# A change to a kernel

A Trainium2 kernel in raw Bass. Each change is traced through the code before it is run; then its result is given, and at the end why.

## The inputs

From the reference program:

~~~python
D_MODEL = 1024
BATCH = 1
SEQ = 256
DEPTH = 2
N_A = DEPTH // 2
N_B = DEPTH - N_A
GLA_HEADS = 4
GLA_DK = (D_MODEL // 2) // GLA_HEADS
GLA_DV = D_MODEL // GLA_HEADS
GLA_GATE_RANK = 16
GLA_TAU = 16.0
GLA_CHUNK = 64
GLA_COLS = (GLA_HEADS * GLA_DK, GLA_HEADS * GLA_DK, GLA_HEADS * GLA_DV, GLA_HEADS * GLA_DV, GLA_GATE_RANK)
GLA_SPLITS = list(np.cumsum(GLA_COLS)[:-1].tolist())
GLA_IN = int(sum(GLA_COLS))
DIFF_HEADS = 8
DIFF_DH = 64
DIFF_VD = 2 * DIFF_DH
Q_BLOCK = 128
MLP_HIDDEN = 4 * D_MODEL
NORM_EPS = 1e-6
DEPTH_2 = 1
MEM_LEN = 256
EPS = 1e-6
NEG_INF = -1e30
CONV_DIM = D_MODEL
CONV_KERNEL = 31
SSD_INNER = 2 * D_MODEL
SSD_HEAD_DIM = 64
SSD_HEADS = SSD_INNER // SSD_HEAD_DIM
SSD_GROUPS = 4
SSD_STATE = 128
SSD_CONV = 4
SSD_CHUNK = 128
SSD_XBC = SSD_INNER + 2 * SSD_GROUPS * SSD_STATE
ATTN_HEADS = 16
ATTN_KV_HEADS = 4
ATTN_HEAD_DIM = 64
ATTN_DIM = ATTN_HEADS * ATTN_HEAD_DIM
ATTN_KV_DIM = ATTN_KV_HEADS * ATTN_HEAD_DIM
ATTN_WINDOW = 128
def setup_inputs(seed=0):
    out = dict(first_inputs(seed))
    for name, value in second_inputs(seed + 1).items():
        if name != "x":
            out[name + "_2"] = value
    return out
def setup_inputs(seed=0):
    import zlib
    import numpy as np
    out = dict(_drawn_inputs(seed))
    spreads = {}
    factors = {'a_head_norm': 4.422,
     'kv_norm': 6.182,
     'k_norm': 8.0,
     'b_norm': 8.0,
     'b_q_norm': 8.0,
     'b_lambda': 8.0,
     'b_head_norm': 7.392,
     'rel_table_2': 8.0,
     'norm_mix_2': 8.0,
     'gate_bias_2': 8.0,
     'conv_dw_b_2': 8.0,
     'conv_ln_g_2': 8.0,
     'conv_ln_b_2': 25.029,
     'ssd_conv_b_2': 8.0,
     'ssd_D_2': 64.0,
     'ssd_norm_g_2': 8.0,
     'attn_q_norm_2': 8.0,
     'attn_k_norm_2': 8.0,
     'attn_sinks_2': 33.061,
     'norm_xattn_2': 8.0,
     'norm_mem_2': 8.0,
     'xattn_q_norm_2': 8.0,
     'xattn_k_norm_2': 8.0,
     'norm_mlp_2': 6.603}
    for name, (base, spread) in spreads.items():
        noise = np.random.default_rng([zlib.crc32(name.encode()), seed]).standard_normal(out[name].shape)
        drawn = base * np.exp(spread * noise) if base else spread * noise
        out[name] = __import__('jax').numpy.asarray(drawn.astype(out[name].dtype))
    for name, factor in factors.items():
        out[name] = (out[name] * factor).astype(out[name].dtype)
    return out
~~~

## The kernel

This version passes the check below. Parts that the changes do not touch are left out, as marked.

~~~python
from contextlib import ExitStack
import numpy as np
import concourse.bass as bass
from concourse import mybir
F32 = mybir.dt.float32
F32R = mybir.dt.float32r
BF16 = mybir.dt.bfloat16
ALU = mybir.AluOpType
ACT = mybir.ActivationFunctionType
AX = mybir.AxisListType
P = 128
D = 1024
T = 256
KC = D // P
NT = T // P
EPS = 1e-6
NEG = -1e30
GLA_HEADS, GLA_RANK, GLA_TAU = 4, 16, 16.0
DIFF_HEADS, DIFF_DH = 8, 64
LAMBDA_INIT = 0.8 - 0.6 * float(np.exp(-0.3))
TAPS, SSD_TAPS = 31, 4
SSD_HEADS, SSD_GROUPS = 32, 4
SWA_HEADS, SWA_KV, SWA_DH = 16, 4, 64
SWA_PAIRS = SWA_HEADS // 2
X_HEADS = 4
HID_GROUPS = 4
BAND = 3 * P
def region():
    def xbc(g):
        return [("xbc", 4 * g + k) for k in range(4)] + [("xbc", 16 + g), ("xbc", 20 + g)]
    def zs(g):
        return [("z", 4 * g + k) for k in range(4)]
    x, z = xbc(0), zs(0)
    out = x[0:2] + z[0:1] + x[2:4] + z[1:2] + x[4:6] + z[2:4]
    for g in range(3):
        x, gates = xbc(g + 1), [("gate", KC * g + n) for n in range(KC)]
        out += x + gates + zs(g + 1)
    return out + [("k", 0), ("k", 1), ("v", 0), ("v", 1)] + [("q", n) for n in range(8)]
REGION = region()
R_LEAD, R_GROUP, R_END = 10, 18, 76
# ... lines 41 to 46 stand in the diff
         xd=(2, 3), sc=(4, 5, 9, 10), combine=(9, 13), norm=8),
    dict(cb=0, quad=(1, 3, 8, 12), turn=(2, 3), y=(6, 7, 13, 14), sums=(11, 17), exp=(1, 3, 11, 12), eb=(7, 14), squares=(9, 16),
         xd=(2, 3), sc=(4, 5, 12, 13), combine=(8, 15), norm=5),
)
LN_MEAN, LN_VAR = 1, 5
NORM_SLOTS = list(range(10, 20))
def taps_of(chunks):
    pairs = [chunks[i:i + 2] for i in range(0, len(chunks), 2)]
    return [(i, k) for pair in pairs for k in range(TAPS) for i in pair]
DVE_TAPS, POOL_TAPS = taps_of([6, 7]), taps_of([0, 1, 2, 3, 4, 5])
PAIR_ADDS = TAPS - 1
DOWN = [[(k, n) for k in (j // 2 * 2, j // 2 * 2 + 1) for n in range(j % 2 * 4, j % 2 * 4 + 4)] for j in range(4)]
DOWN += [[(k, n) for n in (2 * p, 2 * p + 1) for k in range(4, 8)] for p in range(4)]
DIFF_OUT = [[(k, n) for k in (j // 2 * 2, j // 2 * 2 + 1) for n in range(j % 2 * 4, j % 2 * 4 + 4)] for j in range(6)]
DIFF_OUT += [[(k, n) for p in pairs for k in (6, 7) for n in (2 * p, 2 * p + 1)] for pairs in ((0, 1), (2, 3))]
HN_K, HN_Q = 2 * DIFF_HEADS, 2 * DIFF_HEADS + 2
PRODUCTS = 3
POOL_SQUARES = 2 * (KC - 2) - 1
C_QK, C_GG, C_GV, C_GO, C_M0 = 0, 8, 16, 24, 32
C_DK, C_DVQ, C_DO, C_M1 = 96, 104, 120, 128
C_CONV, C_R, C_CO, C_Y0, C_Y1 = 192, 208, 284, 292, 300
C_XK, C_XV, C_YC, C_MIX, C_XQ, C_XO, C_M2 = 308, 316, 324, 332, 340, 348, 356
CHUNKS = 420
SLABS = CHUNKS // 2
XA_GLA, XA_MLP0, XA_DIFF, XA_MLP1, XA_MIX, XA_CONV, XA_Y1, XA_SWA, XA_XQ, XA_MLP2 = range(10)
XB_GLA, XB_MLP0, XB_DQ, XB_DO, XB_MLP1, XB_NORM, XB_Y0, XB_MEM, XB_MIX, XB_XO, XB_MLP2 = 0, 1, 5, 6, 7, 11, 12, 13, 14, 15, 16
RING = 4
AHEAD = 3
HI_SLOTS = 4
BANKS = 4
DIFF_BANK = 4
DVQ_AHEAD = 6
DIFF_OPERAND_AT = {8: 0, 9: 1, 10: 2, 11: 3, 12: 4, 14: 5}
DIFF_FILL_AT = {10: 0, 11: 1, 12: 2, 14: 3}
Q_AT = [i for i in range(2 * DIFF_HEADS) if i % 4 < 2]
SWA_BANK = 4
S_Y0, S_Y1, S_XK, S_XV, S_END = 8, 16, 24, 32, 40
S_GROUP3 = R_END - R_LEAD - 3 * R_GROUP
NORMED = [s for s in range(R_END) if REGION[s][0] in ("k", "q")]
S_STATS = 21
S_DUP = (5, 6)
# ... lines 88 to 94 left out
PARAMS = [
    ("a_norm", 8), ("a_head_norm", 2), ("kv_norm", 8), ("b_norm", 8), ("mlp_norm0", 8), ("mlp_norm1", 8),
    ("k_norm", 1), ("b_q_norm", 1), ("b_head_norm", 1), ("norm_mix", 8), ("conv_b", 8), ("ln_g", 8), ("ln_b", 8),
    ("conv_w", KC * TAPS), ("ssd_conv_b", 24), ("ssd_conv_w", 24 * SSD_TAPS), ("ssd_D", 16), ("ssd_norm", 16),
# ... lines 99 to 115 left out
def program(nc, w_d, par_d, con_d, gm_d, x_d, mem_d, band_d, out_d):
    ctx = ExitStack()
    with ctx:
        def sb(name, shape, dt=F32):
            return ctx.enter_context(nc.sbuf_tensor(name, shape, dt))
        def sem(name):
            return ctx.enter_context(nc.semaphore(name))
        raw = sb("raw", [P, RING, 2, D])
        w_hi = sb("w_hi", [P, HI_SLOTS, KC, P], F32R)
        w_lo = sb("w_lo", [P, HI_SLOTS, KC, P], BF16)
# ... lines 126 to 147 left out
        class XSet:
            def __init__(self, name):
# ... lines 150 to 152 left out
                self.hi_done, self.lo_done, self.bf_done = sem(name + "_hi_done"), sem(name + "_lo_done"), sem(name + "_bf_done")
# ... lines 154 to 223 left out
        s_bc = cut(2, T)
        s_z_at = cut.at
        s_z = cut(4, T)
        PADW = TAPS - 1 + T
        c_in_at = cut.at
        c_in = cut(KC, PADW)
        c_out = cut(KC, T)
        s_tmp = cut(2, T)
        s_prod = cut(2, T)
        temps_at = cut.at
        s_xd2 = cut(512)
        s_xd = cut(NT, 512)
        s_e_at = cut.at
        s_e = cut(2, 4 * P)
        s_sc = cut(2, 4 * P)
        s_cb = cut(3, P)
        s_off = cut(2, P)
        s_sq = cut(2, T)
        s_eb = rstd_mem[:].rearrange("p (a b) -> p a b", a=2)
        s_rg = sumsq
        c_tmp = Cut(s_e_at)(2, T)
        c_prod = (hn_rb, hn_sqb, s_prod)
        c_sq = (hn_sqb[:, 0], hn_sqb[:, 1], hn_rb[:, 0], hn_rb[:, 1], s_prod[:, 0], s_prod[:, 1], sqtmp[:], lnt[:, 0])
        w_k2, w_v, w_q = s_tmp, Cut(s_bc_at)(NT, 256), Cut(c_in_at)(8, T)
        cut = Cut(temps_at)
        w_kd = cut(SWA_KV, T)
        w_bias = cut(2, 2, T)
        w_p = cut(2, 2, T + 1)
        w_pt = cut(2, 2, T)
        w_st = cut(2, 8)
        x_rk = cut(2, T)
        w_o = c_out
        x_sq = Cut(s_z_at)(2, 2, T)
        x_mem = x_k = Cut(s_x_at)(KC, T)
        x_v = Cut(s_x_at + KC * T)(NT, D)
        x_q = Cut(gate_b_at)(KC, T)
        cut = Cut(gate_c_at)
        x_p = cut(2, 2, T)
        x_pt = cut(2, 2, T)
        x_st = Cut(0)(2, 8)
# ... lines 264 to 269 stand in the diff
        split_hi, split_lo = sem("split_hi"), sem("split_lo")
        par_done, con_done, mask_done, mem_in = [sem(n) for n in ("par_done", "con_done", "mask_done", "mem_in")]
        norm_in, in_done = sem("norm_in"), [sem("in_done0"), sem("in_done1")]
        set_done, bf_set, pad_set = sem("set_done"), sem("bf_set"), sem("pad_set")
        sq_step = sem("sq_step")
        stat_mm, ln_done, rstd_done = sem("stat_mm"), sem("ln_done"), sem("rstd_done")
        sq_done = sem("sq_done")
        hn_sq, hn_mm, hn_ln, hn_r, hn_out = [sem("hn_" + n) for n in ("sq", "mm", "ln", "r", "out")]
        out_done = sem("out_done")
        band_set, band_mm, band_out, band_in = sem("band_set"), sem("band_mm"), sem("band_out"), [sem("band_in0"), sem("band_in1")]
        dve_step = sem("dve_step")
        act_step = sem("act_step")
        ga = {n: sem("g_" + n) for n in ("z", "zs", "logit", "abs", "sp", "la", "d", "e", "qk", "s", "m", "silu",
                                         "c", "x", "o", "sq", "og", "n", "r", "on")}
        da = {n: sem("d_" + n) for n in ("s", "max", "p", "a", "t", "at", "o", "sq", "n", "r", "on", "lam", "lame", "half")}
        ca = {n: sem("c_" + n) for n in ("sig", "in", "tap", "prod", "add", "mean", "xc", "sq", "var", "r", "norm", "silu")}
        sa = {n: sem("s_" + n) for n in ("tap", "silu", "z", "dtf", "dts", "dt", "dtx", "dta", "dte", "da", "cs", "bias", "x", "xd", "cb", "cbs", "c", "e",
                                         "sc", "y", "yd", "sq", "n", "r", "on", "eb", "nx", "gb")}
        merged_done = sem("merged_done")
        gate_done = sem("gate_done")
        wa = {n: sem("w_" + n) for n in ("dup", "kd", "s", "ss", "max", "m", "p", "r", "t", "pt", "o", "out")}
        xa = {n: sem("x_" + n) for n in ("sq", "mm", "r", "out", "s", "max", "p", "n", "t", "pt", "o")}
        block = ctx.enter_context(nc.Block())
        def stat_rstd(bank=6):
            return ps[:, bank, 0:T]
        def stat_tok(bank=6):
            return ps[:, bank, T:T + NT]
        def down_sums(n):
            return ps[:, 4 + n // 2, n % 2 * T:(n % 2 + 1) * T]
        def down_pair(p):
            return ps[:, 4 + p, :].rearrange("p (n t) -> p n t", n=2)
        def gate_sums(n):
            return ps[:, n // 2, n % 2 * T:(n % 2 + 1) * T]
        def gate_pair(p):
            return ps[:, p, :].rearrange("p (n t) -> p n t", n=2)
        def diff_sums(n):
            return gate_sums(n)
        def gla_out(h):
            return ps[:, (2, 2, 4, 6)[h], :]
        def gla_sums(h):
# ... lines 310 to 325 left out
        def _(sp):
# ... lines 327 to 329 left out
            for s in range(RING):
                sp.dma_start(raw[:, s].rearrange("p a b -> p (a b)"), w_d[s]).then_inc(slab_in[s], 16)
# ... lines 332 to 337 left out
            def slab(s, i):
                sp.wait_ge(hi_done, 2 * (s - RING) + 2)
                sp.wait_ge(lo_done, 2 * (s - RING) + 2)
                sp.dma_start(raw[:, i].rearrange("p a b -> p (a b)"),
                             w_d[bass.ds(s, 1)].rearrange("o p a -> p (o a)")).then_inc(slab_in[i], 16)
            with sp.Fori(1, SLABS // RING) as r:
                for i in range(RING):
                    slab(RING * r + i, i)
            for s in range(SLABS // RING * RING, SLABS):
                slab(s, s % RING)
        @block.tensor
        def _(pe):
# ... lines 350 to 353 left out
            def chunk_hi(c, j, X, build, banks=BANKS):
                s, bank = j % HI_SLOTS, j % banks
                pe.wait_ge(hi_done, c + 1)
                if not isinstance(c, int) or c >= banks:
                    pe.wait_ge(bank_free, c - banks + 1)
                for k in range(KC):
                    if build is not None:
                        pe.wait_ge(X.lo_done, KC * build + k + 1)
                    mm(ps[:, bank, 0:T], w_hi[:, s, k], X.hi[:, k], start=k == 0, stop=False)
                    mm(ps[:, bank, 0:T], w_hi[:, s, k], X.lo[:, k], start=False, stop=False)
            def chunk_rest(c, j, X, build, banks=BANKS):
                s, bank = j % HI_SLOTS, j % banks
                pe.wait_ge(lo_done, c + 1)
                for k in range(KC):
                    if build is not None:
                        pe.wait_ge(X.bf_done, KC * build + k + 1)
                    last = mm(ps[:, bank, 0:T], w_lo[:, s, k], X.bf[:, k], start=False, stop=k == KC - 1)
                last.then_inc(gemm_done, 1)
            def opening_chunk(c, j, X, build, evicted):
                s, bank, late = j % HI_SLOTS, j % BANKS, (6, 7)
                to = ps[:, bank, 0:T]
                def products(ks):
                    for k in ks:
                        pe.wait_ge(X.lo_done, KC * build + k + 1)
                        mm(to, w_hi[:, s, k], X.hi[:, k], start=k == 0, stop=False)
                        mm(to, w_hi[:, s, k], X.lo[:, k], start=False, stop=False)
                def rests(ks):
                    for k in ks:
                        pe.wait_ge(X.bf_done, KC * build + k + 1)
                        last = mm(to, w_lo[:, s, k], X.bf[:, k], start=False, stop=k == KC - 1)
                    return last
                pe.wait_ge(hi_done, c + 1)
                pe.wait_ge(bank_free, evicted)
                products(range(6))
                pe.wait_ge(lo_done, c + 1)
# ... lines 389 to 391 left out
            def token_half(c, X, build, banks=BANKS):
                t = c % 2
                first, bank = c - t, c % banks
                s = slice(first % HI_SLOTS, first % HI_SLOTS + 2)
                at = slice(t * P, (t + 1) * P)
                pe.wait_ge(hi_done, first + 2)
                pe.wait_ge(lo_done, first + 2)
                pe.wait_ge(bank_free, c - banks + 1)
                if build is not None:
                    pe.wait_ge(X.bf_done, KC * build + KC)
                    pe.wait_ge(X.lo_done, KC * build + KC)
                to = ps[:, bank, 0:T].rearrange("p (s n) -> p s n", s=2)
                for k in range(KC):
                    mm(to, X.hi[:, k, at], w_hi[:, s, k], start=k == 0, stop=False)
                    mm(to, X.lo[:, k, at], w_hi[:, s, k], start=False, stop=False)
                for k in range(KC):
                    last = mm(to, X.bf[:, k, at], w_lo[:, s, k], start=False, stop=k == KC - 1)
# ... lines 409 to 412 left out
            def square_chunk(c, slot, j, X, build, sums, first, last):
                s, ready = slot % HI_SLOTS, {0: (0, 1), 2: (2, 3), 4: (4, 5, 6, 7)}.get(j, ())
                pe.wait_ge(hi_done, c + 1)
                for i, (k, n) in enumerate(DOWN[j]):
                    if k in ready and n == DOWN[j][0][1]:
                        pe.wait_ge(X.lo_done, KC * build + k + 1)
                    opens = first and k == 0 and n % 2 == 0
                    mm(sums(n), w_hi[:, s, i], X.hi[:, k], start=opens, stop=False)
                    mm(sums(n), w_hi[:, s, i], X.lo[:, k], start=False, stop=False)
                pe.wait_ge(lo_done, c + 1)
                for i, (k, n) in enumerate(DOWN[j]):
                    if k in ready and n == DOWN[j][0][1]:
                        pe.wait_ge(X.bf_done, KC * build + k + 1)
                    done = mm(sums(n), w_lo[:, s, i], X.bf[:, k], start=False, stop=last and (k, n) == DOWN[j][-1] and j >= 4)
# ... lines 427 to 591 left out
            def v_or_q(i):
# ... lines 593 to 598 left out
                if i - 1 in Q_AT:
                    head_sums(DIFF_HEADS + Q_AT.index(i - 1))
# ... lines 601 to 616 left out
            def out_squares(j):
                c, order = C_DO + j, DIFF_OUT[j]
                s = c % HI_SLOTS
                parts = [order] if j < 6 else [order[0:4], order[4:8]]
                pe.wait_ge(hi_done, c + 1)
                for i, part in enumerate(parts):
                    for a, (k, n) in enumerate(part, len(part) * i):
                        pe.wait_ge(XB.lo_done, KC * XB_DO + k + 1)
                        mm(diff_sums(n), w_hi[:, s, a], XB.hi[:, k], start=k == 0 and n % 2 == 0, stop=False)
                        mm(diff_sums(n), w_hi[:, s, a], XB.lo[:, k], start=False, stop=False)
                    pe.wait_ge(lo_done, c + 1)
                    for a, (k, n) in enumerate(part, len(part) * i):
                        pe.wait_ge(XB.bf_done, KC * XB_DO + k + 1)
                        last = mm(diff_sums(n), w_lo[:, s, a], XB.bf[:, k], start=False, stop=k == KC - 1 and n % 2 == 1)
# ... lines 631 to 680 left out
            chunk(C_CONV + 2, C_CONV + 2, XA, None)
            pe.wait_ge(sa["dts"], 1)
            for t in range(NT):
                last = nc.tensor.transpose(ps[:, 5, t * SSD_HEADS:(t + 1) * SSD_HEADS], dt_rows[:, t * P:(t + 1) * P],
                                           ident[0:SSD_HEADS, 0:SSD_HEADS])
            last.then_inc(sa["dt"], 1)
            chunks(C_CONV + 3, 5, XA, None)
            for c0 in (C_CONV + 8,):
                with pe.Fori(0, 1) as r:
                    for j in range(8):
                        chunk(c0 + 8 * r + j, c0 + j, XA, None)
            def region_chunk(s):
                c, bank = C_R + s, R_BANKS[s % 3]
                kind, n = REGION[s]
                tokens = kind == "v"
                first = c - n if tokens else c
                pe.wait_ge(hi_done, first + 2 if tokens else c + 1)
                if tokens:
                    pe.wait_ge(lo_done, first + 2)
                if s < 3:
                    pe.wait_ge(bank_free, C_CONV + (14, 14, 16)[s])
                else:
                    pe.wait_ge(freed[R_BANKS.index(bank)], s // 3)
                if tokens:
                    pair = slice(first % HI_SLOTS, first % HI_SLOTS + 2)
                    at = slice(n * P, (n + 1) * P)
                    to = ps[:, bank, 0:T].rearrange("p (s n) -> p s n", s=2)
                    for k in range(KC):
                        mm(to, XB.hi[:, k, at], w_hi[:, pair, k], start=k == 0, stop=False)
                        mm(to, XB.lo[:, k, at], w_hi[:, pair, k], start=False, stop=False)
                    for k in range(KC):
                        last = mm(to, XB.bf[:, k, at], w_lo[:, pair, k], start=False, stop=k == KC - 1)
                    if n == 0:
                        last.then_inc(token_done, 1)
                    else:
                        last.then_inc(gemm_done, 2)
                    return
                if s == 0:
                    pe.wait_ge(XB.lo_done, KC * XB_NORM + KC)
                    pe.wait_ge(XB.bf_done, KC * XB_NORM + KC)
# ... lines 721 to 727 stand in the diff
            da_m = s_small[:, 6]
            def running_sums():
                pe.wait_ge(sa["da"], 1)
                for t in range(NT):
                    at = slice(t * SSD_HEADS, (t + 1) * SSD_HEADS)
                    mm(ps[:, 4, 128 + t * SSD_HEADS:128 + (t + 1) * SSD_HEADS], upto_m, da_m[:, at], start=True, stop=True)
                last = mm(ps[:, 4, 256:256 + SSD_HEADS], ones[:], da_m[:, 0:SSD_HEADS], start=True, stop=True)
                last.then_inc(sa["cs"], 1)
            def ssd_cb(g):
                pe.wait_ge(sa["silu"], 6 * g + 6)
                if g:
                    pe.wait_ge(sa["e"], 4 * g)
                for i, (s, l) in enumerate(((0, 0), (1, 1), (0, 1))):
                    last = mm(ps[:, 5, i * P:(i + 1) * P], s_bc[:, 0, s * P:(s + 1) * P], s_bc[:, 1, l * P:(l + 1) * P], start=True, stop=True)
                last.then_inc(sa["cb"], 1)
            def ssd_turn(g, t):
                if t:
                    pe.wait_ge(sa["xd"], 3 * g + 1)
                elif g:
                    pe.wait_ge(sa["r"], g)
                else:
                    pe.wait_ge(sa["bias"], 1)
                for k in range(4):
                    last = nc.tensor.transpose(ps[:, 4, k * P:(k + 1) * P], s_x[:, 4 * g + k, t * P:(t + 1) * P], ident)
                last.then_inc(sa["x"], 1)
            def ssd_quad(g, q, t):
                n = (2 * g + q) * NT + t
                if q or t:
                    pe.wait_ge(sa["e"], n)
                else:
                    pe.wait_ge(sa["cbs"], g + 1)
                for i in range(4):
                    h = t * SSD_HEADS + 8 * g + 4 * q + i
                    mm(ps[:, 5, i * P:(i + 1) * P], da_m[:, h:h + 1].to_broadcast([P, P]), upto_m, start=i == 0, stop=False)
                last = mm(ps[:, 5, :].rearrange("p (h l) -> p h l", h=4), later_b[:], ident_b[:].unsqueeze(1).to_broadcast([P, 4, P]),
                          start=False, stop=True)
                last.then_inc(sa["c"], 1)
            def ssd_y(g, q, t):
                n = (2 * g + q) * NT + t
# ... lines 767 to 807 left out
            def norm_sums(i):
                if i in NORM_SLOTS:
                    k = NORM_SLOTS.index(i)
# ... lines 811 to 815 left out
            for s in range(R_END):
                g, i = (s - R_LEAD) // R_GROUP, (s - R_LEAD) % R_GROUP
# ... lines 818 to 821 left out
                if (g, i) == (3, LN_MEAN):
                    pe.wait_ge(ca["tap"], len(DVE_TAPS))
                    pe.wait_ge(ca["add"], len(POOL_TAPS) // 2 // TAPS * PAIR_ADDS)
# ... lines 825 to 846 left out
            def duplicate(pair):
                if pair == 0:
# ... lines 849 to 852 left out
                for g in range(2):
                    for i in range(2):
                        last = mm(ps[64 * i:64 * i + 64, 6, g * T:(g + 1) * T], ident[:, 64 * g:64 * g + 64], w_k2[:, pair], start=True, stop=True)
                last.then_inc(wa["dup"], 1)
            def s_chunk(m):
                ssd_step(3, S_GROUP3 + m)
                if m in S_DUP:
                    duplicate(S_DUP.index(m))
# ... lines 861 to 939 left out
            def x_values(h):
                pe.wait_ge(xa["pt"], h + 1)
                if h >= 2:
                    pe.wait_ge(XB.lo_done, KC * XB_XO + 2 * h - 2)
# ... lines 944 to 979 left out
        def _(act):
# ... lines 981 to 988 left out
            def cut_hi(c, j):
                if isinstance(c, int) and c >= CHUNKS:
                    return
                if j % 2 == 0:
                    if isinstance(c, int):
                        act.wait_ge(slab_in[j // 2 % RING], 16 * (c // 2 // RING + 1))
                    else:
                        act.wait_ge(slab_in[j // 2 % RING], 2 * (c - j % 8) + 16)
                if not isinstance(c, int) or c >= HI_SLOTS:
                    act.wait_ge(gemm_done, c - HI_SLOTS + 1)
                nc.scalar.copy(w_hi[:, j % HI_SLOTS].rearrange("p k n -> p (k n)"),
                               raw[:, j // 2 % RING, j % 2]).then_inc(hi_done, 1)
            def operand(X, build, k, src, gain=None):
                if gain is None:
                    nc.scalar.copy(X.hi[:, k], src).then_inc(X.hi_done, 1)
                    nc.scalar.copy(X.bf[:, k], src).then_inc(X.bf_done, 1)
                else:
                    A(X.hi[:, k], src, ACT.Copy, scale=gain).then_inc(X.hi_done, 1)
# ... lines 1007 to 1027 left out
            def residual(c0, X, build, gain):
                cut_hi(c0 + AHEAD, c0 + AHEAD)
                for n in range(8):
                    if n < 7:
                        cut_hi(c0 + n + 1 + AHEAD, c0 + n + 1 + AHEAD)
                    act.wait_ge(bank_free, c0 + n + 1)
                    operand(X, build, n, H[:, n], pcol(gain, n))
            def pair_operands(pair, c0, X, build, gain):
                act.wait_ge(bank_free, c0 + 2 * pair + 2)
                for n in (2 * pair, 2 * pair + 1):
                    A(X.hi[:, n], H[:, n], ACT.Copy, scale=pcol(gain, n)).then_inc(X.hi_done, 1)
                for n in (2 * pair, 2 * pair + 1):
                    A(X.bf[:, n], H[:, n], ACT.Copy, scale=pcol(gain, n)).then_inc(X.bf_done, 1)
            def mlp(c0, m, nu, stats_at, X, build, gain):
# ... lines 1042 to 1045 left out
                def group(g, first, last):
                    c = c0 + 16 * g
                    for j in range(8):
                        cut_hi(c + j + AHEAD, o + j + AHEAD)
# ... lines 1050 to 1053 left out
                    for j in range(8):
                        cut_hi(c + 8 + j + AHEAD, o + j + AHEAD)
# ... lines 1056 to 1067 left out
            for k in range(KC):
                act.wait_ge(in_done[k // 4], 16)
                A(XA.hi[:, k], H[:, k], ACT.Copy, scale=pcol("a_norm", k)).then_inc(XA.hi_done, 1)
# ... lines 1071 to 1080 left out
            for n in range(8):
                cut_hi(n + AHEAD, n + AHEAD)
# ... lines 1083 to 1114 left out
            def out_operand(h):
                act.wait_ge(ga["on"], h + 1)
                for half in range(2):
                    A(XB.hi[:, 2 * h + half], g_og[:, h % 2, half], ACT.Copy, scale=pcol("a_head_norm", half)).then_inc(XB.hi_done, 1)
                for half in range(2):
                    A(XB.bf[:, 2 * h + half], g_og[:, h % 2, half], ACT.Copy, scale=pcol("a_head_norm", half)).then_inc(XB.bf_done, 1)
            for u in range(2 * GLA_HEADS):
                for c in (8 + 2 * u, 9 + 2 * u):
                    cut_hi(c + AHEAD, c + AHEAD)
# ... lines 1124 to 1159 left out
            cut_hi(C_DK + AHEAD, C_DK + AHEAD)
            for n in range(9):
                if n < 7:
                    cut_hi(C_DK + n + 1 + AHEAD, C_DK + n + 1 + AHEAD)
                if n == 0:
                    rms(2, rstd, rtok)
                if n < 8:
                    A(XB.hi[:, n], H[:, n], ACT.Copy, scale=pcol("b_norm", n)).then_inc(XB.hi_done, 1)
# ... lines 1168 to 1176 left out
            def q_norm(i):
                if i - 1 in Q_AT:
                    h = Q_AT.index(i - 1)
                    head_sq(DIFF_HEADS + h, C_DVQ + i - 1, d_q[:, h])
                if i - 2 in Q_AT:
                    head_rstd(DIFF_HEADS + Q_AT.index(i - 2))
            def v_or_q(i):
                c = C_DVQ + i + AHEAD
# ... lines 1185 to 1228 left out
            for u in range(2 * DIFF_HEADS):
# ... lines 1230 to 1245 left out
                if u in DIFF_FILL_AT:
                    j = DIFF_FILL_AT[u]
                    cut_hi(C_DO + j + AHEAD, C_DO + j + AHEAD)
# ... lines 1249 to 1266 left out
            for n in range(2):
                cut_hi(C_CONV + n + AHEAD, C_CONV + n + AHEAD)
            rms(4, rstd)
            cut_hi(C_CONV + 2 + AHEAD, C_CONV + 2 + AHEAD)
# ... lines 1271 to 1276 left out
            def conv_products(n):
                for _ in range(n):
# ... lines 1279 to 1281 left out
                    w = pcol("conv_w", i * TAPS + k)
# ... lines 1283 to 1293 left out
            for n in range(16):
                if n > 2:
                    cut_hi(C_CONV + n + AHEAD, C_CONV + n + AHEAD)
# ... lines 1297 to 1305 left out
            def xbc_silu(n):
                evicted(REGION.index(("xbc", n)))
                x = s_x[:, n] if n < 16 else s_bc[:, (n - 16) // 4]
                A(x, x, ACT.Silu, bias=pcol("ssd_conv_b", n)).then_inc(sa["silu"], 1)
            def z_silu(n):
                s = REGION.index(("z", n))
                act.wait_ge(gemm_done, C_R + s + 1)
# ... lines 1313 to 1315 left out
            def gate_tanh(branch, n):
                if branch == 0 and n == 0:
                    act.wait_ge(sa["gb"], 1)
                evicted(REGION.index(("gate", KC * branch + n)))
# ... lines 1320 to 1388 left out
            def conv_operand(ks):
                act.wait_ge(gemm_done, C_R)
# ... lines 1391 to 1393 left out
            def norm_step(i):
                if i - 1 in NORM_SLOTS:
                    head_rstd(HN_K + NORM_SLOTS.index(i - 1))
                if i in NORM_SLOTS:
                    k = NORM_SLOTS.index(i)
# ... lines 1399 to 1401 left out
                    else:
                        act.wait_ge(bank_free, C_R + s + 1)
# ... lines 1404 to 1406 left out
            for s in range(R_END):
                cut_hi(C_R + s + AHEAD, C_R + s + AHEAD)
                g, i = (s - R_LEAD) // R_GROUP, (s - R_LEAD) % R_GROUP
# ... lines 1410 to 1417 left out
                if g < 3:
                    silu_step(g, i)
                    conv_products(PRODUCTS_AT[i])
# ... lines 1421 to 1454 left out
            def s_cast(m):
                cut_hi(C_CO + m + AHEAD, C_CO + m + AHEAD)
            def s_rest(m):
# ... lines 1458 to 1463 left out
                if m in S_DUP:
                    pair = S_DUP.index(m)
                    act.wait_ge(wa["dup"], pair + 1)
                    nc.scalar.copy(w_kd[:, 2 * pair:2 * pair + 2].rearrange("p a b -> p (a b)"), ps[:, 6, :]).then_inc(wa["kd"], 1)
# ... lines 1468 to 1480 left out
                if m in S_MEM:
                    k = S_MEM.index(m)
# ... lines 1483 to 1530 left out
            cut_hi(C_YC + AHEAD, C_YC + AHEAD)
            for n in range(KC):
                if n < 7:
                    cut_hi(C_YC + n + 1 + AHEAD, C_YC + n + 1 + AHEAD)
# ... lines 1535 to 1556 left out
            def ahead(n):
                cut_hi(C_XQ + n + AHEAD, C_XQ + n + AHEAD)
            ahead(0)
            ahead(1)
            rms(6, rstd)
            ahead(2)
            q_sq(0)
            ahead(3)
            pair_rstd(4)
            ahead(4)
            q_sq(1)
            x_exp(0)
            ahead(5)
            pair_rstd(5)
            q_sq(2)
            ahead(6)
            x_turned(0)
            x_exp(1)
            ahead(7)
            pair_rstd(6)
            x_operand(0)
            q_sq(3)
            x_turned(1)
            pair_rstd(7)
            x_exp(2)
            x_operand(1)
            x_turned(2)
            x_exp(3)
            x_operand(2)
            x_turned(3)
            x_operand(3)
            residual(C_XO, XA, XA_MLP2, "norm_mlp2")
            mlp(C_M2, 2, 7, 0, None, None, None)
            for n in range(KC):
                act.wait_ge(bank_free, C_M2 + 56 + n // 2 * 2 + 2)
                act.dma_start(out_d[:, n], H[:, n]).then_inc(out_done, 16)
            act.wait_ge(out_done, 16 * KC)
        @block.vector
        def _(dve):
            V = nc.vector
            TT, TS, STT = V.tensor_tensor, V.tensor_scalar, V.scalar_tensor_tensor
            step = [0]
            def done(ins):
                ins.then_inc(dve_step, 1)
# ... lines 1601 to 1611 stand in the diff
            def operand_lo(X, n, k, src, gain=None):
                dve.wait_ge(X.hi_done, n)
                hi = X.hi[:, k].bitcast(F32)
                if gain is None:
                    TT(X.lo[:, k], src, hi, ALU.subtract).then_inc(X.lo_done, 1)
                else:
                    STT(X.lo[:, k], src, gain, hi, ALU.mult, ALU.subtract).then_inc(X.lo_done, 1)
            def scaled(c, j, to, banks=BANKS):
                TT(to, got(c, j, banks), rstd[:], ALU.mult).then_inc(bank_free, 1)
            pairs = [GLA_HEADS + DIFF_HEADS // 2]
            def tokens(c, to, r, banks=BANKS):
                t = c % 2
                if t == 0:
                    pairs[0] += 1
                    dve.wait_ge(token_done, pairs[0])
                else:
                    dve.wait_ge(gemm_done, c + 1)
                TS(to[:, t], ps[:, c % banks, 0:T], r[:, t:t + 1], None, ALU.mult).then_inc(bank_free, 1)
            def residual(c0, X, build, gain):
                for n in range(8):
                    c = c0 + n
                    cut_lo(c + AHEAD, c + AHEAD)
                    TT(H[:, n], got(c, c), H[:, n], ALU.add).then_inc(bank_free, 1)
                    if n:
                        operand_lo(X, KC * build + n, n - 1, H[:, n - 1], pcol(gain, n - 1))
                operand_lo(X, KC * build + 8, 7, H[:, 7], pcol(gain, 7))
            def head_out(k, x, gain):
                dve.wait_ge(hn_r, k + 1)
                STT(x, x, gain, hn_rb[:, k % 2], ALU.mult, ALU.mult).then_inc(hn_out, 1)
            def pair_sum(pair, c0, sums):
                dve.wait_ge(gemm_done, c0 + 4 + pair + 1)
                add_pair(pair, sums)
            def add_pair(pair, sums):
                h = H[:, 2 * pair:2 * pair + 2]
                TT(h, sums, h, ALU.add).then_inc(bank_free, 2)
            def pair_lo(pair, X, build, gain):
                for n in (2 * pair, 2 * pair + 1):
                    operand_lo(X, KC * build + n + 1, n, H[:, n], pcol(gain, n))
            def last_squares(nu):
                done(TT(hn_sqb[:], H[:, 6:8], H[:, 6:8], ALU.mult))
# ... lines 1652 to 1654 left out
            def mlp(c0, m, nu, xb_build0, X, build, gain):
                o = c0 % 8
                def group(g, first, last):
                    c = c0 + 16 * g
                    n0 = KC * (xb_build0 + g)
                    for j in range(8):
                        cut_lo(c + j + AHEAD, o + j + AHEAD)
                        i = 32 * m + 8 * g + j
                        if not isinstance(i, int) or i >= 2:
# ... lines 1664 to 1669 left out
                    for j in range(8):
                        if last and j >= 5:
                            pair_sum(j - 5, c0 + 56, down_pair(j - 5))
                        if not last or X is None or j <= 5:
                            cut_lo(c + 8 + j + AHEAD, o + j + AHEAD)
# ... lines 1675 to 1682 left out
                    if last and X is not None:
                        pair_lo(3, X, build, gain)
                        last_squares(nu + 1)
                        for j in (6, 7):
                            cut_lo(c + 8 + j + AHEAD, o + j + AHEAD)
# ... lines 1688 to 1693 left out
            for c in range(AHEAD):
                cut_lo(c, c)
            dve.wait_ge(split_hi, 1)
            TT(z_lo, pcol("w_z", 0, Z_COLS), z_hi.bitcast(F32), ALU.subtract).then_inc(split_lo, 1)
            for n in range(8):
                cut_lo(n + AHEAD, n + AHEAD)
# ... lines 1700 to 1709 left out
            for t in range(NT):
                dve.wait_ge(ga["sp"], t + 1)
                STT(g_la[:, t], ps[:, 4 + t, :], 0.0, g_lt[:, t], ALU.min, ALU.subtract).then_inc(ga["la"], 1)
# ... lines 1713 to 1735 left out
            def gated(h):
                dve.wait_ge(ga["sq"], h + 1)
                dve.wait_ge(ga["silu"], 1)
                if h >= 2:
                    dve.wait_ge(XB.bf_done, 2 * (h - 1))
                    dve.wait_ge(XB.lo_done, 2 * (h - 1))
# ... lines 1742 to 1745 left out
            for u in range(2 * GLA_HEADS + 2):
# ... lines 1747 to 1752 left out
                if u < 2 * GLA_HEADS:
                    for c in (8 + 2 * u, 9 + 2 * u):
                        cut_lo(c + AHEAD, c + AHEAD)
# ... lines 1756 to 1791 left out
            for n in range(10):
                if n < 8:
                    cut_lo(C_DK + n + AHEAD, C_DK + n + AHEAD)
# ... lines 1795 to 1800 left out
            def v_or_q(i):
                if i - 1 in Q_AT:
                    c = C_DVQ + i - 1
                    dve.wait_ge(bank_free, c)
                    scaled(c, c, d_q[:, Q_AT.index(i - 1)], banks=2)
                if 0 < i < 2 * DIFF_HEADS:
                    c = C_DVQ + i + AHEAD - 1
                    cut_lo(c, c)
            def q_out(i):
                if i - 3 in Q_AT:
                    h = Q_AT.index(i - 3)
# ... lines 1812 to 1816 left out
            done(TT(d_lam[:, 4:5], d_lam[:, 3:4], d_lam[:, 2:3], ALU.subtract))
# ... lines 1818 to 1839 left out
            for u in range(2 * DIFF_HEADS):
# ... lines 1841 to 1844 left out
                if u in DIFF_FILL_AT:
                    j = DIFF_FILL_AT[u]
                    cut_lo(C_DO + j + AHEAD - 1, C_DO + j + AHEAD - 1)
# ... lines 1848 to 1878 left out
            TT(dt_lo.rearrange("p k h -> p (k h)"), pcol("w_dt", 0, KC * SSD_HEADS),
               dt_hi.rearrange("p k h -> p (k h)").bitcast(F32), ALU.subtract).then_inc(split_lo, 1)
# ... lines 1881 to 1884 left out
            def conv_taps(count):
                for _ in range(count):
# ... lines 1887 to 1889 left out
                    x, w = c_in[:, i, k:k + T], pcol("conv_w", i * TAPS + k)
# ... lines 1891 to 1893 left out
                    else:
                        dve.wait_ge(ca["tap"], DVE_TAPS.index((i, k - 1)) + 1)
                        to = tap_sums(i) if k < TAPS - 1 else c_out[:, i]
                        STT(to, x, w, tap_sums(i), ALU.mult, ALU.add).then_inc(ca["tap"], 1)
            def conv_in(i):
                dve.wait_ge(ca["sig"], i + 1)
                TT(c_in[:, i, TAPS - 1:], c_in[:, i, TAPS - 1:], c_tmp[:, i % 2], ALU.mult).then_inc(ca["in"], 1)
            def norm_x(k):
                if k >= 2:
                    dve.wait_ge(XB.bf_done, KC * XB_NORM + k - 1)
                    dve.wait_ge(XB.lo_done, KC * XB_NORM + k - 1)
                STT(s_tmp[:, k % 2], H[:, k], pcol("norm_mix", k), rstd[:], ALU.mult, ALU.mult).then_inc(sa["nx"], 1)
            for n in range(16):
                c = C_CONV + n
                i = n // 2
                cut_lo(c + AHEAD, c + AHEAD)
# ... lines 1910 to 1913 left out
                scaled(c, c, c_in[:, i, TAPS - 1:] if n % 2 == 0 else c_tmp[:, i % 2])
# ... lines 1915 to 1938 left out
            def evict(s):
# ... lines 1940 to 1942 left out
                c, x = C_R + s, ps[:, R_BANKS[s % 3], 0:T]
# ... lines 1944 to 1996 left out
            def ssd_combine(g, q):
# ... lines 1998 to 2009 left out
                s = REGION.index(("z", 4 * g + 3))
# ... lines 2011 to 2032 left out
            def norm_out(i):
                if i - 2 in NORM_SLOTS:
                    k = NORM_SLOTS.index(i - 2)
# ... lines 2036 to 2040 left out
            for s in range(R_END):
                cut_lo(C_R + s + AHEAD, C_R + s + AHEAD)
                g, i = (s - R_LEAD) // R_GROUP, (s - R_LEAD) % R_GROUP
# ... lines 2044 to 2087 left out
            def s_lo(m):
                cut_lo(C_CO + m + AHEAD, C_CO + m + AHEAD)
# ... lines 2090 to 2105 left out
            def s_rest(m):
# ... lines 2107 to 2116 left out
                if m in S_MEM:
                    k = S_MEM.index(m)
# ... lines 2119 to 2163 left out
            for n in range(KC):
                cut_lo(C_YC + n + AHEAD, C_YC + n + AHEAD)
# ... lines 2166 to 2171 left out
            def xq_chunk(n):
                c = C_XQ + n
                cut_lo(c + AHEAD, c + AHEAD)
# ... lines 2175 to 2221 left out
        def _(pool):
            G = nc.gpsimd
            steps = [0]
            def sum_squares(nu, src, ready, base, n=KC):
                for k in range(n):
                    pool.wait_ge(ready, base(k))
                    if k == 0:
                        if nu:
                            pool.wait_ge(stat_mm, nu)
                        G.tensor_tensor(sumsq[:], src[:, k], src[:, k], ALU.mult).then_inc(sq_step, 1)
                        steps[0] += 1
                    else:
                        pool.wait_ge(sq_step, steps[0])
                        G.tensor_tensor(sqtmp[:], src[:, k], src[:, k], ALU.mult).then_inc(sq_step, 1)
                        steps[0] += 1
                        pool.wait_ge(sq_step, steps[0])
                        G.tensor_tensor(sumsq[:], sumsq[:], sqtmp[:], ALU.add).then_inc(sq_step, 1)
                        steps[0] += 1
            def first_squares():
                for i in range(4):
                    pool.wait_ge(in_done[i // 2], 16)
                    h = H[:, 2 * i:2 * i + 2]
                    G.tensor_tensor(x_squares[:, min(i, 1)], h, h, ALU.mult).then_inc(sq_step, 1)
                    steps[0] += 1
                    if i:
                        pool.wait_ge(sq_step, steps[0])
                        G.tensor_tensor(x_squares[:, 0], x_squares[:, 0], x_squares[:, 1], ALU.add).then_inc(sq_step, 1)
                        steps[0] += 1
                        pool.wait_ge(sq_step, steps[0])
                G.tensor_tensor(sumsq[:], x_squares[:, 0, 0:T], x_squares[:, 0, T:2 * T], ALU.add).then_inc(sq_step, 2 * KC - 1 - steps[0])
                steps[0] = 2 * KC - 1
            def residual_squares(nu, c0):
                sum_squares(nu, H, bank_free, lambda k: c0 + k + 1)
            def pair_squares(nu, c0):
                sum_squares(nu, H, bank_free, lambda k: c0 + k // 2 * 2 + 2, KC - 2)
                steps[0] += 2 * KC - 1 - POOL_SQUARES
            def mlp(c0, m, xb_build0):
                def group(g):
                    for j in range(8):
                        pool.wait_ge(bank_free, c0 + 16 * g + j + 1)
                        pool.wait_ge(XB.lo_done, KC * (xb_build0 + g) + j - 1)
                        pool.wait_ge(XB.bf_done, KC * (xb_build0 + g) + j - 1)
                        G.tensor_tensor(m_sq[:, j % 2], m_relu[:, j % 2], m_relu[:, j % 2], ALU.mult).then_inc(sq_done, 1)
                for g in range(HID_GROUPS):
                    group(g)
            G.memset(ones[:], 1.0)
            G.memset(eps[:], EPS)
            G.memset(one[:], 1.0).then_inc(set_done, 1)
            G.memset(g_z, 1.0).then_inc(ga["zs"], 1)
            first_squares()
            for h in range(GLA_HEADS - 1):
                pool.wait_ge(ga["og"], h + 1)
                pool.wait_ge(ga["r"], h + 1)
                G.tensor_tensor(g_og[:, h % 2], g_og[:, h % 2], g_ro[:, h % 2].unsqueeze(1).to_broadcast([P, 2, T]),
                                ALU.mult).then_inc(ga["on"], 1)
            pair_squares(1, C_GO)
            mlp(C_M0, 0, XB_MLP0)
            pair_squares(2, C_M0 + 56)
            pool.wait_ge(gemm_done, C_DK)
            pool.wait_ge(bank_free, C_DK)
            for k in range(KC):
                G.tensor_scalar(XB.bf[:, k], H[:, k], pcol("b_norm", k), None, ALU.mult).then_inc(XB.bf_done, 1)
            pair_squares(3, C_DO)
            mlp(C_M1, 1, XB_MLP1)
# ... lines 2286 to 2296 stand in the diff
            pool.wait_ge(sa["on"], 4 * SSD_GROUPS)
            def bias(u):
                p, t = u // 2, u % 2
                nk = (t + 1) * P
                if u >= 2:
                    pool.wait_ge(wa["ss"], u - 1)
                skew = bass.AP(band_d.tensor, 2 * p * BAND + P - 1 + (1 - t) * P, [[SWA_HEADS * BAND - 1, P], [BAND, 2], [1, nk]])
                pool.dma_start(w_bias[:, u % 2, :, 0:nk], skew).then_inc(band_in[u % 2], 16)
            def mem_square(k):
                pool.wait_ge(mem_in, 16)
                if k == 0:
                    pool.wait_ge(stat_mm, 5)
                    G.tensor_tensor(sumsq[:], x_mem[:, k], x_mem[:, k], ALU.mult).then_inc(sq_step, 1)
                    steps[0] += 1
                    return
                pool.wait_ge(sq_step, steps[0])
                G.tensor_tensor(sqtmp[:], x_mem[:, k], x_mem[:, k], ALU.mult).then_inc(sq_step, 1)
                steps[0] += 1
                pool.wait_ge(sq_step, steps[0])
                G.tensor_tensor(sumsq[:], sumsq[:], sqtmp[:], ALU.add).then_inc(sq_step, 1)
                steps[0] += 1
            bias(0)
            bias(1)
            pool.wait_ge(XB.bf_done, KC * (XB_Y0 + 1))
            pool.wait_ge(XB.lo_done, KC * (XB_Y0 + 1))
            pool.dma_start(x_mem, mem_d).then_inc(mem_in, 16)
            for u in range(2, 2 * SWA_PAIRS):
                bias(u)
                if 2 <= u < 6:
                    mem_square(2 * (u - 2))
                    mem_square(2 * (u - 2) + 1)
            residual_squares(6, C_MIX)
            residual_squares(7, C_XO)
            mlp(C_M2, 2, XB_MLP2)
def constants():
    i = np.arange(P)
    con = np.zeros((P, NCON), np.float32)
    def put(name, a):
        con[0:a.shape[0], CCOL[name]:CCOL[name] + a.shape[1]] = a
# ... lines 2336 to 2361 left out
def stream(x):
# ... lines 2363 to 2373 left out
    def turns(a, b):
        return [c for pair in zip(a, b) for c in pair]
# ... lines 2376 to 2389 left out
    assert len(out) == CHUNKS
# ... lines 2391 to 2394 left out
def parameters(x):
# ... lines 2396 to 2419 left out
    put("conv_w", x["conv_dw_w_2"][0].reshape(TAPS, KC, P).transpose(2, 1, 0).reshape(P, -1))
# ... lines 2421 to 2446 left out
~~~

## The check

Each version is built for the chip and then run in the instruction-level simulator with its race detector on. The run must end, and the outputs must be finite and agree with the reference within bounds. A version can fail by a data race, a semaphore race, a deadlock, NaN or inf, wrong values, a read of memory that it has not written, or a refusal by the build. The simulator fills memory that was never written with NaN and refuses most reads of bytes that still belong to an earlier tile.

## Change 1, to the kernel above

~~~diff
--- before.py
+++ after.py
@@ -41,6 +41,9 @@
 R_BANKS = (1, 0, 3)
 PRODUCTS_AT = (0, 2, 4, 2, 4, 2, 4, 2, 3, 4, 3, 4, 0, 1, 1, 1, 1, 3)
 TAPS_AT = (2, 0, 0, 0, 0, 0, 0, 2, 1, 0, 1, 3, 3, 0, 3, 3, 3, 3)
+POOL_LO_AT = (1, 5, 9)
+CONV_PRODUCTS = 38
+POOL_LO = [R_LEAD + R_GROUP * g + i + 3 for g in range(3) for i in POOL_LO_AT]
 TANH_AT = {14: (0, 1), 15: (2, 3, 4), 16: (5, 6, 7)}
 SLOTS = (
     dict(cb=0, quad=(1, 3, 5, 7), turn=(2, 3), y=(6, 8, 11, 12), sums=(12, 16), exp=(1, 3, 5, 7), eb=(8, 12), squares=(10, 14),
@@ -264,6 +267,7 @@
         slab_in = [sem(f"slab_in{i}") for i in range(RING)]
         hi_done = sem("hi_done")
         lo_done = sem("lo_done")
+        pool_lo = sem("pool_lo")
         gemm_done, token_done = sem("gemm_done"), sem("token_done")
         bank_free = sem("bank_free")
         freed = [sem(f"freed{i}") for i in range(len(R_BANKS))]
@@ -721,7 +725,10 @@
                 for k in range(KC):
                     mm(ps[:, bank, 0:T], w_hi[:, c % HI_SLOTS, k], XB.hi[:, k], start=k == 0, stop=False)
                     mm(ps[:, bank, 0:T], w_hi[:, c % HI_SLOTS, k], XB.lo[:, k], start=False, stop=False)
-                pe.wait_ge(lo_done, c + 1)
+                if s in POOL_LO:
+                    pe.wait_ge(pool_lo, POOL_LO.index(s) + 1)
+                else:
+                    pe.wait_ge(lo_done, c if s - 1 in POOL_LO else c + 1)
                 for k in range(KC):
                     last = mm(ps[:, bank, 0:T], w_lo[:, c % HI_SLOTS, k], XB.bf[:, k], start=False, stop=k == KC - 1)
                 last.then_inc(gemm_done, 1)
@@ -1601,11 +1608,15 @@
                 step[0] += 1
                 dve.wait_ge(dve_step, step[0])
             def cut_lo(c, j):
-                if isinstance(c, int) and c >= CHUNKS:
+                if isinstance(c, int) and (c >= CHUNKS or c - C_R in POOL_LO):
                     return
                 dve.wait_ge(hi_done, c + 1)
+                after_pool = isinstance(c, int) and c - 2 - C_R in POOL_LO
+                if after_pool:
+                    dve.wait_ge(pool_lo, POOL_LO.index(c - 2 - C_R) + 1)
                 TT(w_lo[:, j % HI_SLOTS].rearrange("p k n -> p (k n)"), raw[:, j // 2 % RING, j % 2],
-                   w_hi[:, j % HI_SLOTS].rearrange("p k n -> p (k n)").bitcast(F32), ALU.subtract).then_inc(lo_done, 1)
+                   w_hi[:, j % HI_SLOTS].rearrange("p k n -> p (k n)").bitcast(F32),
+                   ALU.subtract).then_inc(lo_done, 2 if after_pool else 1)
             def got(c, j, banks=BANKS):
                 dve.wait_ge(gemm_done, c + 1)
                 return ps[:, j % banks, 0:T]
@@ -2286,11 +2297,25 @@
             pair_squares(4, C_M1 + 56)
             pool.wait_ge(band_out, 16)
             G.memset(c_in[:, :, 0:TAPS - 1], 0.0).then_inc(pad_set, 1)
+            lo_at = [0]
+            def products_by(s):
+                n = CONV_PRODUCTS + 5 * (R_LEAD // 2)
+                for i in range(R_LEAD, s):
+                    n += PRODUCTS_AT[(i - R_LEAD) % R_GROUP]
+                return n
+            def low_part(s):
+                c = C_R + s
+                pool.wait_ge(hi_done, c + 1)
+                G.tensor_tensor(w_lo[:, c % HI_SLOTS].rearrange("p k n -> p (k n)"), raw[:, c // 2 % RING, c % 2],
+                                w_hi[:, c % HI_SLOTS].rearrange("p k n -> p (k n)").bitcast(F32), ALU.subtract).then_inc(pool_lo, 1)
             for pair in range(len(POOL_TAPS) // 2 // TAPS):
                 both = c_out[:, 2 * pair:2 * pair + 2]
                 for k in range(1, TAPS):
                     a = PAIR_ADDS * pair + k - 1
                     pool.wait_ge(ca["prod"], 2 * (TAPS * pair + k + 1))
+                    while lo_at[0] < len(POOL_LO) and products_by(POOL_LO[lo_at[0]] - AHEAD) < 2 * (TAPS * pair + k + 1):
+                        low_part(POOL_LO[lo_at[0]])
+                        lo_at[0] += 1
                     if k > 1:
                         pool.wait_ge(ca["add"], a)
                     G.tensor_tensor(both, both, c_prod[a % PRODUCTS][:], ALU.add).then_inc(ca["add"], 1)
~~~

### Trace

1. Hunks in order.
 - Constants: POOL_LO_AT, CONV_PRODUCTS and POOL_LO (region steps).
 - A new semaphore, pool_lo.
 - region_chunk on PE: the wait before the w_lo products changes.
 - cut_lo on DVE: skips POOL_LO chunks, waits pool_lo two chunks later, and increments lo_done by 2 there.
 - Pool: `low_part` reads raw and w_hi, writes w_lo and increments pool_lo. `products_by` and `lo_at` place it inside the tap-add loop.

2. Indices. With R_LEAD=10 and R_GROUP=18, POOL_LO = 14, 18, 22, 32, 36, 40, 50, 54, 58. Adding C_R=208 gives chunks 222, 226, 230, 240, 244, 248, 258, 262, 266. All are even, so each is the first half of its slab. The w_lo slots are 2,2,2,0,0,0,2,2,2. All nine steps lie below 76-12=64, so none is a k, v or q chunk, and the token path keeps its old counts. DVE's other integer cut_lo calls touch c up to 210 on the conv side and C_CO+m+3 or more afterwards, so only the region's calls meet the membership test.

3. The lo_done count. After cut_lo(221) it is 222. Chunk 222 is skipped. Chunk 223 adds 1, making 223. Chunk 224 has c-2-C_R=14, so it waits pool_lo >= 1 and adds 2, making 225. The old count is restored, since 224 chunks plus one is 225. The last case is the same: 265 leaves 266, 267 leaves 267, 268 leaves 269. The closest POOL_LO entries are 4 apart, so chunk c+2 is never itself skipped.

4. PE waits. Step 14 waits pool_lo >= 1, which is the write of w_lo slot 2. Step 15 has s-1=14, so it waits lo_done >= c = 223, reached exactly when cut_lo(223) ends. Step 16 waits 225, reached by cut_lo(224). Middle case, s=36: pool_lo >= 5. Last case, s=58: pool_lo >= 9. Step 59 waits lo_done >= 267, again the count after cut_lo(267). Only DVE increments lo_done and only Pool increments pool_lo in the printed lines. Can a skipped value let PE through early? At 223 the preceding value is 222, so no.

5. Raw reuse. SP reloads a slot after `lo_done, 2 * (s - RING) + 2`. For the slab holding 222 and 223 (slab 111, reloaded by slab 115) this is lo_done >= 224. The count goes 223 then 225, and the step to 225 comes after DVE waited pool_lo >= 1. Pool's read of raw[:, 3, 0] is therefore finished before the DMA overwrites it. The slot index agrees: 222//2%4 = 3 and 115%4 = 3. The wait on hi_done is unchanged. The increment of 2 covers exactly this edge.

6. w_hi and w_lo reuse. Could ACT overwrite w_hi slot 2 with chunk 226 while Pool reads 222? cut_hi(226) waits gemm_done >= 223. Chunk 222's last matmul follows PE's wait on pool_lo >= 1, so Pool is done. Could Pool write w_lo slot 2 while PE still reads chunk 218? `pool.wait_ge(hi_done, c + 1)` needs 223, and cut_hi(222) came after gemm_done >= 219, so PE has finished 218. DVE's later write for chunk 234 comes after its hi_done, hence after gemm_done 231, hence after Pool's write for 230. Each pair is closed by a semaphore chain rather than by issue order.

7. Source bytes. Pool reads raw without a slab_in wait of its own. cut_hi waited on slab_in before the copy that increments hi_done. For an odd chunk it relies on the even one before it, but here the chunk is even and the wait is its own. The raw data has therefore landed when hi_done reaches c+1.

8. Legality. The operands are SBUF only: fp32 raw, fp32 bitcast of w_hi, and bf16 w_lo. The Trainium skill's GPSIMD page bars only PSUM here and lists elementwise tensor_tensor as something the engine runs. Pool already writes bf16 into XB.bf with tensor_scalar in this kernel. The arithmetic is the same fp32 subtraction. That page also warns that consecutive Pool instructions are no barrier between cores. low_part touches neither c_out nor c_prod, and each partition stays on its own core, so no neighbouring Pool instruction depends on it.

9. Product counts. One group of PRODUCTS_AT sums to 0+2+4+2+4+2+4+2+3+4+3+4+0+1+1+1+1+3 = 41. Before the groups `38 + 5 * 5` gives 63. 63 + 3*41 = 186, and len(POOL_TAPS) = 6*31 = 186. ACT's lead lines are left out, but the total fits. If that count were wrong, Pool would still be guarded by hi_done, so only progress could suffer.

10. Where Pool emits each low_part. ACT runs cut_hi(C_R+s_p) at step s_p-3, before that step's products. Trigger counts:
 - s_p=14: products_by(11)=63. The next needed count 64 would be k=0 of pair 1, which the loop does not visit, so the trigger is 66 at pair 1, k=1.
 - s_p=18: 75, trigger 76.
 - s_p=22: 86, trigger 88.
 - s_p=32, 36: 104 and 116, triggers 106 and 118.
 - s_p=40: 127, trigger 128, at pair 2, k=1.
 - s_p=50, 54, 58: 145, 157, 168, triggers 146, 158, 170.
 All are at most 186, so all nine are emitted, in order. Each wait for products comes after the matching cut_hi in ACT's stream.

11. Can these block? DVE meets the pool_lo wait at step s_p-1. For eight of the nine, the trigger product falls in ACT step s_p-3: for s_p=18, step 15 takes 75 to 77; for s_p=22, step 19 takes 86 to 90; for s_p=40, 127 to 131. For s_p=14, step 11 reaches 65 and product 66 falls in ACT step 12, while DVE stalls at step 13. That leaves one step of lead. Product 66 is the second for pair 1, k=1, add a=30. Its buffer reuses add 27's, and Pool issues that add before the trigger. ACT's cut_hi at step 12 is chunk 223 and needs gemm_done >= 220, that is region step 11 finished, which uses no pool_lo.

12. The other direction. PE stops at step 14 for pool_lo; Pool needs ACT step 12. Lines for silu_step, the evictions and the PE slots are left out. A cycle would need ACT, by step 12, to wait, directly or through another engine, for DVE work behind the `pool_lo` wait of step 13 or for PE work behind the one of step 14, and no printed line shows such a wait. The tap adds wait only for ca["prod"] and ca["add"], and low_part waits only for hi_done, already ahead in ACT's order.

13. Weighing. The riskiest access is Pool's read of raw against SP's reload, closed by `dve.wait_ge(pool_lo, ...)` before the increment of 2 on lo_done. Slot reuse, counts and operands close too. What remains is a possible deadlock at the first low_part, where the margin is one step and some lines are unseen; nothing printed supports it. The forecast is that the version passes.

Verdict before the run: it passes the check (chance of passing: 87 in 100).

### Result

The version passed the check. It also gave the right result on a Trainium2 chip.

## Why change 1 passed

A near version failed with a data race:

~~~text
RaceCondition: Single-core race (core 0)
WRITE(raw) without proper synchronization with prior op READ(raw) which is Pool instruction #172, but this WRITE is only synchronized with Pool instructions through #171. The current op is SDMA packets on HWDGE queue of SP (qSPDynamicHW) engines 0,1,2,3,4,5,6,7,8,9,10,11,12,13,14,15 (#122 on engine 0).
Prior Instruction I-19456 :  PL TensorTensor wait:S[hi_done]>=226 out=[dt.bfloat16@w_lo_set+1024:[[4096, 128], [1, 1024]]] in=[dt.float32@raw_set+1024:[[8192, 128], [1, 1024]], dt.float32@w_hi_set+1024:[[4096, 128], [1, 1024]]] op=AluOpType.subtract  update:S[pool_lo]++1
[cut]
~~~

From that version to this one:

~~~diff
--- before.py
+++ after.py
@@ -42,5 +42,5 @@
 PRODUCTS_AT = (0, 2, 4, 2, 4, 2, 4, 2, 3, 4, 3, 4, 0, 1, 1, 1, 1, 3)
 TAPS_AT = (2, 0, 0, 0, 0, 0, 0, 2, 1, 0, 1, 3, 3, 0, 3, 3, 3, 3)
-POOL_LO_AT = (1, 4, 7)
+POOL_LO_AT = (1, 5, 9)
 CONV_PRODUCTS = 38
 POOL_LO = [R_LEAD + R_GROUP * g + i + 3 for g in range(3) for i in POOL_LO_AT]
~~~

The weakest place is SP's reload of `raw` while Pool reads it. SP never waits on `pool_lo`, only on `hi_done` and on `lo_done` reaching `2 * (s - RING) + 2`, so Pool's read must be folded into `lo_done`.

In this version every Pool chunk is even. Chunk 222 shares slab 111 with 223, and slab 115 reloads it at `lo_done` 224. DVE leaves 223 after chunk 223. It then runs `dve.wait_ge(pool_lo, ...)` before chunk 224, whose increment of 2 gives 225. The reload therefore follows Pool's read.

The near version's `POOL_LO_AT = (1, 4, 7)` gives steps 14, 17 and 20, so 17 is chunk 225, an odd one. The message names that read: `hi_done` >= 226, with offset 1024 in both `raw` and `w_lo`. Slab 112 holds 224 and 225, and slab 116 reloads it at `lo_done` 226. There the count is 225 after chunk 224. Chunk 226 adds a plain 1 and reaches 226, while the wait for Pool's 225 comes only at chunk 227. The write has nothing ordering it after the read.

`(1, 5, 9)` with even group offsets keeps all nine chunks even. The deciding rule, that the reload's threshold must lie past the `pool_lo` wait, comes from the code; the message confirms it. The chip run gave the right result.

The trace in hindsight. The forecast was right. Step 5 decided it: threshold 224, count 223 then 225, with the `pool_lo` wait between. Step 2 supplied the fact it rests on, that all nine chunks are even, though step 5 did not say an odd chunk would break the edge. Recounted: chunks 222 to 266, product total 186, triggers 66 to 170. Steps 9, 11 and 12 leaned on left-out ACT, eviction and PE lines; the result settles the deadlock doubt for this program, one-step lead at the first `low_part` included.

To carry over. When one engine takes over some reads of a shared staging buffer and its completion is folded into another engine's counter, compute the counter value that releases each buffer for both the even and the odd half, and check that the fold comes before it.
